# A change to a kernel

A Trainium2 kernel in raw Bass. Each change is traced through the code before it is run; then its result is given, and at the end why.

## The inputs

From the reference program:

~~~python
D_MODEL = 1024
BATCH = 1
SEQ = 256
DEPTH = 2
D_FF = 2816
FFN_RESIDUAL_SCALE = 0.5
EPS = 1e-6
BLOCK_Q = 128
A_WIDTH = 512
A_CONV = 3
B_WIDTH = 512
B_CONV = 31
C_HEADS = 4
C_QK_DIM = 64
C_V_DIM = 2 * C_QK_DIM
C_QK_WIDTH = C_HEADS * 2 * C_QK_DIM
C_V_WIDTH = C_HEADS * C_V_DIM
D_HEADS = 8
D_HEAD_DIM = 64
D_WIDTH = D_HEADS * D_HEAD_DIM
N_BRANCHES = 4
IN_SPLITS = (A_WIDTH, A_WIDTH, A_WIDTH,
             2 * B_WIDTH,
             C_QK_WIDTH, C_QK_WIDTH, C_V_WIDTH,
             D_WIDTH, D_WIDTH, D_WIDTH, D_HEADS,
             N_BRANCHES * D_MODEL)
IN_WIDTH = sum(IN_SPLITS)
GRID_W = 64
ROPE_THETA = 10000.0
HEAD_DIM = 64
BLOCK = 128
WINDOW = 128
A_HEADS = 6
A_KV_HEADS = 2
B_HEADS = 6
B_KV_HEADS = 2
C_NOPE = 64
C_ROPE = 32
C_V = 64
C_Q_RANK = 192
C_KV_RANK = 128
A_W = A_HEADS * HEAD_DIM
A_KV_W = A_KV_HEADS * HEAD_DIM
B_W = B_HEADS * HEAD_DIM
B_KV_W = B_KV_HEADS * HEAD_DIM
C_W = C_HEADS * C_V
MIX_W = A_W + B_W + C_W
IN_COLS = 2656
def setup_inputs(seed=0):
    out = dict(first_inputs(seed))
    for name, value in second_inputs(seed + 1).items():
        if name != "x":
            out[name + "_2"] = value
    return out
def setup_inputs(seed=0):
    import zlib
    import numpy as np
    out = dict(_drawn_inputs(seed))
    spreads = {}
    factors = {'b_conv_b': 2.764,
     'b_ln_b': 5.746,
     'c_lam_k2': 8.0,
     'norm_g_2': 8.0,
     'a_q_norm_2': 8.0,
     'a_k_norm_2': 8.0,
     'b_sink_2': 8.0,
     'c_q_norm_2': 8.0,
     'c_kv_norm_2': 8.0,
     'final_g_2': 2.676}
    for name, (base, spread) in spreads.items():
        noise = np.random.default_rng([zlib.crc32(name.encode()), seed]).standard_normal(out[name].shape)
        drawn = base * np.exp(spread * noise) if base else spread * noise
        out[name] = __import__('jax').numpy.asarray(drawn.astype(out[name].dtype))
    for name, factor in factors.items():
        out[name] = (out[name] * factor).astype(out[name].dtype)
    return out
~~~

## The kernel

This version passes the check below. Parts that the changes do not touch are left out, as marked.

~~~python
from contextlib import ExitStack
import numpy as np
import concourse.bass as bass
from concourse import mybir
ALU = mybir.AluOpType
ACT = mybir.ActivationFunctionType
AX = mybir.AxisListType.X
F32 = mybir.dt.float32
F32R = mybir.dt.float32r
BF16 = mybir.dt.bfloat16
P = 128
T = 256
NT = T // P
D = 1024
KD = D // P
FF = 2816
EPS = 1e-6
DEPTH = 2
HID = 512
KH = HID // P
CW = 2048
RING = 3
SLOTS = 5
AHEAD = 3
GF = T
NG = FF // GF
A_CONV = 3
B_CONV = 31
MASKED = -1e30
FFN_CH = 3 * NG
COLS_CH = 23
MERGE_CH = 24
WO_CH = 4
AT_FFN1 = 0
AT_COLS = AT_FFN1 + FFN_CH
AT_MERGE = AT_COLS + COLS_CH
AT_WO = AT_MERGE + MERGE_CH
AT_FFN2 = AT_WO + WO_CH
LAYER_CH = AT_FFN2 + FFN_CH
BLOCK1_CH = DEPTH * LAYER_CH
Z_AQ, Z_AK, Z_AV, Z_CQ, Z_CKV, Z_CKR, Z_BQ, Z_BK, Z_BV, Z_W = 0, 384, 512, 640, 832, 960, 992, 1376, 1504, 1632
Z_CHUNKS = [192, 192, 256, 192, 160, 192, 192, 256]
assert sum(Z_CHUNKS) == Z_W
Z_CH = len(Z_CHUNKS)
AT_UQ = Z_CH + 2
AT_UKV = AT_UQ + 1
GATES = (Z_CH, Z_CH + 1, AT_UKV + 1, AT_UKV + 2)
AT_WOUT = GATES[-1] + 1
LAYER2_CH = AT_WOUT + 4
STREAM_CH = BLOCK1_CH + DEPTH * LAYER2_CH
TOTAL_CH = STREAM_CH + RING
UQ_W, UKV_W, QR = 384, 512, 192
# ... lines 53 to 65 left out
CST = {}
# ... lines 67 to 70 left out
CST_W = _at
CST2 = CST["win"][0]
COLS = (14, 15, 0, 2, 1, 3, 22, 4, 5, 6, 7, 8, 9, 10, 11, 12, 13, 16, 17, 18, 19, 20, 21)
BRANCH = (0, 2, 3, 1)
V_PAIRS = (14, 20)
Z_PAIRS = {"lat": (3, 4), "aq": (0, 1), "kv": (2, 7), "bq": (5, 6)}
HCOLS = (("lat", 0), ("lat", 1), ("aq", 0), ("aq", 1), ("uq", 0), ("ukv", 0), ("kv", 0), ("kv", 1), ("bq", 0), ("bq", 1),
         ("gate", 3), ("gate", 0), ("gate", 1), ("gate", 2))
OUT_ORDER = (3, 0, 1, 2)
# ... lines 80 to 96 left out
LOAD = load_order()
# ... lines 98 to 105 left out
        at = l * LAYER_CH + AT_MERGE
        for j in range(8):
            a = at + 6 * BRANCH[j // 2] + 3 * (j % 2)
            for half in range(2):
                wide[at + 3 * j + half] = (a, a + 1, half, 256, 256)
    for l in range(DEPTH):
        at = BLOCK1_CH + l * LAYER2_CH
        for p, (name, half) in enumerate(HCOLS):
            if name in Z_PAIRS:
                a, b = Z_PAIRS[name]
                wide[at + p] = (at + a, at + b, half, Z_CHUNKS[a], Z_CHUNKS[b])
    return wide
WIDE = wide_chunks()
def wide_count(c):
    return sum(1 for x in WIDE if x <= c and WIDE[x][2] == 0)
def landed_counts():
    totals, counts = [0] * SLOTS, []
    for c in range(STREAM_CH):
        totals[c % SLOTS] += 32 if c in WIDE else 16
        counts.append(totals[c % SLOTS])
    return counts
LANDED = landed_counts()
GROUPS1 = 8
def mix_steps():
    before = {}
    def at(slot, *step):
        before.setdefault(slot, []).append(step)
    for tap in range(B_CONV):
        at(4 + tap * 30 // B_CONV, "conv", tap, 0)
        at(6 + tap * 28 // B_CONV, "conv", tap, 1)
    for tap, s in enumerate((12, 13, 14)):
        at(s, "a_conv", tap)
    at(15, "a_split")
    at(35, "ln_stats")
    at(35, "ln_apply")
    at(37, "ln_back")
    at(40, "ln_silu")
# ... lines 143 to 164 left out
        for half in range(2):
# ... lines 166 to 175 left out
MIX = mix_steps()
COLS_V = (2, 3, 6, 7)
COLS_A = tuple(i for i in COLS if i not in COLS_V)
HYB_V = tuple(i for name, i in HCOLS if name == "gate")
HYB_A = tuple((name, t) for name, i in HCOLS if name != "gate" and i == 0 for t in range(NT))
def chunk_width(c):
    if c in WIDE:
        return 4 * (WIDE[c][3] + WIDE[c][4])
    i = LOAD[c] - BLOCK1_CH
    if i < 0:
        return CW
    i %= LAYER2_CH
    if i < Z_CH:
        return KD * Z_CHUNKS[i]
    return {AT_UQ: 2 * UQ_W, AT_UKV: UKV_W}.get(i, CW)
# ... lines 191 to 193 left out
    before = {}
    def at(slot, *step):
        before.setdefault(int(2 * slot), []).append(step)
# ... lines 197 to 224 left out
    for half in range(2 * AT_WOUT + 4):
# ... lines 226 to 232 left out
HYB = hybrid_steps()
def steps_before(steps, step, kind):
    return sum(1 for x in steps[:steps.index(step)] if x[0] == kind)
def program(nc, stream, x_in, pre_gain, post_gain, par1, par2, cst_in, out):
    ctx = ExitStack()
    with ctx:
        def sb(name, shape, dt=F32):
            return ctx.enter_context(nc.sbuf_tensor(name, shape, dt))
        def sem(name):
            return ctx.enter_context(nc.semaphore(name))
        whi = sb("whi", [P, SLOTS, CW], F32R)
        at = nc.sbuf_base
        sb("slots", [P, SLOTS, CW])
        raw = nc.alloc_sbuf_tensor_at("raw", [P, SLOTS, CW], F32, offset=at)
        wlo = nc.alloc_sbuf_tensor_at("wlo", [P, SLOTS, CW], F32R, offset=at)
        h = sb("h", [P, NT, D])
        xhi = sb("xhi", [P, KD, T], F32R)
        xlo = sb("xlo", [P, KD, T], F32R)
# ... lines 251 to 256 left out
        gpre = sb("gpre", [P, D])
# ... lines 258 to 270 left out
        ps = ctx.enter_context(nc.psum_tensor("ps", [P, 8, 512], F32))
        def area(a, n):
            return mix[:, a:a + n]
# ... lines 274 to 279 left out
        PB = T + B_CONV - 1
        PA = T + A_CONV - 1
# ... lines 282 to 298 left out
        def yview(i):
            return yar[:, i, :].rearrange("p (m t) -> p m t", m=KH)
# ... lines 301 to 313 left out
        def cs(name):
            a, b = CST[name]
            return cst[:, a:b] if b <= CST2 else cst[:, a - CST2 + P:b - CST2 + P]
        ident = cs("ident")
        dist = cs("dist").rearrange("p (t k) -> p t k", t=NT)
        mask = cs("mask").rearrange("p (t k) -> p t k", t=NT)
        win = cs("win").rearrange("p (t k) -> p t k", t=NT)
        rope = cs("rope").rearrange("p (t k) -> p t k", t=NT)
        def pr1(name):
            a, b = PAR1[name]
            return p1[:, a:b]
        def pr2(name):
            a, b = PAR2[name]
            return p2[:, a:b]
        def acc(t):
            return ps[:, 4 + 2 * t:6 + 2 * t, :].rearrange("p a n -> p (a n)")
        score1 = ps[:, 4:6, :].rearrange("p m (i k) -> p i m k", i=2)
        def bank(b):
            return ps[:, b, :]
        def banks(b, n):
            return ps[:, b:b + n, :].rearrange("p a n -> p (a n)")
        landed = [sem(f"landed{i}") for i in range(SLOTS)]
        hi_ready = sem("hi_ready")
        lo_v = sem("lo_v")
        used = sem("used")
        cst_in_s = sem("cst_in")
        ident_in = sem("ident_in")
        x_in_s = [sem(f"x_in{t}") for t in range(NT)]
        gpre_in = sem("gpre_in")
        gpost_in = sem("gpost_in")
        par_in = sem("par_in")
        setup = sem("setup")
        h_ready = sem("h_ready")
        sq_done = sem("sq_done")
        rq_ready = sem("rq_ready")
        rs_ready = sem("rs_ready")
        xn_ready = sem("xn_ready")
        acc_done = sem("acc_done")
        xt_done = sem("xt_done")
        xhi_done = sem("xhi_done")
        x_ready = sem("x_ready")
        silu_done = sem("silu_done")
# ... lines 356 to 410 left out
        cum = nc.dram_tensor("cum", (DEPTH, 8 * T), F32, kind="Internal").ap()
        block = ctx.enter_context(nc.Block())
        def layer1(l):
            return l * LAYER_CH
        def layer2(l):
            return BLOCK1_CH + l * LAYER2_CH
        def cols_taken(eng, l, i):
            if i in COLS_V:
                eng.wait_ge(evac_v, l * len(COLS_V) + COLS_V.index(i) + 1)
            else:
                eng.wait_ge(evac_a, l * len(COLS_A) + COLS_A.index(i) + 1)
        def hyb_taken(eng, l, name, i):
            if name == "gate":
                eng.wait_ge(evac_v, l * len(HYB_V) + (DEPTH * len(COLS_V) + HYB_V.index(i) + 1))
            else:
                eng.wait_ge(evac_a, l * len(HYB_A) + (DEPTH * len(COLS_A) + HYB_A.index((name, i)) + 1))
        def group1(g):
            w, hp = g // 4, g % 2
            return w, (g % 4 // 2 if w == 0 else 1 - g % 4 // 2), hp
        def flip1(i):
            return (0, i) if i < 2 else (1, 3 - i)
        def group(g):
            if g < 2:
                return 2, g, 0, 4
            return (g - 2) // 4, (g - 2) % 4 // 2, g % 2, 3
        def flip2(j):
            return (2, 3, 0, 1)[j // 2], j % 2
        def hyb_free(eng, l, p, b):
            users = [x for x in range(p) if HCOLS[x][0] != "gate" or x % 2 == b]
            if users:
                name, i = HCOLS[users[-1]]
                hyb_taken(eng, l, name, i if name == "gate" else b)
        def score2(g):
            return ps[:, 4:6, :].rearrange("p a (e k) -> p (a e) k", e=2)
        def prob2(g):
            return prob
        def acc_bank(X, t):
            return 4 * t if X >= 3 * DEPTH else 4 + 2 * t
        def turn_bank(X, t):
            return 6 - 4 * t if X > 3 * DEPTH else 4 + 2 * t
        def merged_bank(half, t):
            return (6, 0)[half] + t
        def hbuf(g):
            return 2 if g == NG - 1 else g % 2
        def acc_complete(eng, X, ch, t, n):
            if t and n:
                chunk_used(eng, ch)
            else:
                eng.wait_ge(acc_done, X * 3 + (2 * t + n + 1))
        def chunk_used(eng, ch):
            eng.wait_ge(used, ch + 1)
        @block.sync
        def _(sp):
            for t in range(NT):
                sp.dma_start(h[:, t, :], x_in[t]).then_inc(x_in_s[t], 16)
            for c in range(STREAM_CH):
                if c >= SLOTS:
                    sp.wait_ge(used, c - SLOTS + 1)
                s, w = c % SLOTS, chunk_width(c)
                if c in WIDE:
                    a, b, half, na, nb = WIDE[c]
                    for i, (src, n, o) in enumerate(((a, na, 0), (b, nb, na))):
                        part = stream[src][:, 4 * half * n:4 * half * n + 4 * n]
                        if na == nb:
                            sp.dma_start(raw[:, s, 4 * n * i:4 * n * i + 4 * n], part).then_inc(landed[s], 16)
                        else:
                            sp.dma_start(raw[:, s, 0:w].rearrange("p (k n) -> p k n", k=4)[:, :, o:o + n],
                                         part.rearrange("p (k n) -> p k n", k=4)).then_inc(landed[s], 16)
                else:
                    sp.dma_start(raw[:, s, 0:w], stream[LOAD[c]][:, 0:w]).then_inc(landed[s], 16)
            for t in range(NT):
                for hf in range(2):
                    half = slice(hf * 512, (hf + 1) * 512)
                    sp.wait_ge(xn_ready, 16 * DEPTH + 2 * t + hf + 1)
                    sp.dma_start(out[t][:, half], xn[:, t, half]).then_inc(out_done, 16)
            sp.wait_ge(out_done, 16 * 2 * NT)
        @block.gpsimd
        def _(pool):
            pool.memset(epst[:, :], EPS)
            pool.memset(halft[:, :], -0.5)
            pool.drain()
            def rsqrt(i, n, w, t, add=True, at=0):
                pool.wait_ge(rq_ready, i * 2 + (n + 1))
                if add:
                    pool.tensor_tensor(rtmp[:, t, at:at + w], rq[:, t, at:at + w], epst[:, 0:w], ALU.add)
                    pool.drain()
                pool.tensor_tensor(rs[:, t, at:at + w], rtmp[:, t, at:at + w], halft[:, 0:w], ALU.pow).then_inc(rs_ready, 1)
            def pair(i, w, add=True, at=0):
                for t in range(NT):
                    rsqrt(i, t, w, t, add, at)
            def norms(i):
                for t in range(NT):
                    rsqrt(i + t, 0, 1, t, False)
                    rsqrt(i + t, 1, 1, t, False)
            pair(0, 1, False)
            for l in range(DEPTH):
                norms(l * 8 + 1)
                for step in MIX:
                    kind = step[0]
                    if kind == "ln_stats":
                        pair(l * 8 + 4, 1, False)
                    elif kind == "o_norm":
                        rsqrt(l * 8 + 3, step[1], 4, step[1])
                norms(l * 8 + 5)
                norms(l * 8 + 7)
            for l in range(DEPTH):
                pair(l * 3 + (8 * DEPTH + 1), 2, True, 8)
                pair(l * 3 + (8 * DEPTH + 2), 8, False)
                pair(l * 3 + (8 * DEPTH + 3), 1, False)
        @block.scalar
        def _(act):
            A = act.activation
            def split(ch):
                if ch >= STREAM_CH:
                    return
                s = ch % SLOTS
                act.wait_ge(landed[s], LANDED[ch])
                w = chunk_width(ch)
                A(whi[:, s, 0:w], raw[:, s, 0:w], ACT.Copy).then_inc(hi_ready, 1)
            def square(src, t, n, col):
                A(tmp[:, n * 512:(n + 1) * 512], src, ACT.Square, scale=1.0 / 32,
                  accum_out=rq[:, t, col + n:col + n + 1]).then_inc(sq_done, 1)
                act.drain()
            def squares_acc(X, ch, t, n):
                acc_complete(act, X, ch - 1, t, n)
                square(bank(acc_bank(X, t) + n), t, n, 0)
            def squares_h(X, t):
                for n in range(2):
                    act.wait_ge(h_ready, X * 4 + (2 * t + n + 1))
                    square(h[:, t, n * 512:(n + 1) * 512], t, n, 2)
            def turned(X, t):
                for hf in range(2):
                    act.wait_ge(xt_done, X * 4 + (2 * t + hf + 1))
                    A(xhi[:, 4 * hf:4 * hf + 4, t * P:(t + 1) * P],
                      bank(turn_bank(X, t) + hf).rearrange("p (k n) -> p k n", k=4), ACT.Copy).then_inc(xhi_done, 1)
            def gains(X):
                act.dma_start(gpre[:, :], pre_gain[X + 1].partition_broadcast(P)).then_inc(gpre_in, 16)
                if X < 3 * DEPTH:
                    act.dma_start(gpost[:, :], post_gain[X].partition_broadcast(P)).then_inc(gpost_in, 16)
            def boundary(X, ch, post, last=False):
                split(ch)
# ... lines 552 to 569 left out
            def ffn(ch, f):
                def silu_of(g, c):
                    chunk_used(act, c)
                    if g:
                        act.wait_ge(prod_done, f * NG + g)
                    A(silu, bank(0), ACT.Silu).then_inc(silu_done, 1)
                def hidden(g):
                    if g == 0:
                        act.wait_ge(ht_done, f + 1)
                        src = bank(2)
                    else:
                        act.wait_ge(prod_done, f * NG + g + 1)
                        src = prod
                    A(hhi[hbuf(g)].rearrange("p m t -> p (m t)"), src, ACT.Copy).then_inc(hhi_done, 1)
                silu_of(0, ch)
                split(ch + 3)
                split(ch + 4)
                for g in range(1, NG - 2):
                    c = ch + 3 * g - 1
                    silu_of(g, c)
                    split(c + 3)
                    if g == 1:
                        hidden(0)
                    split(c + 4)
                    hidden(g)
                    split(c + 5)
                for g in (NG - 2, NG - 1):
                    c = ch + FFN_CH - 7 + 2 * (g - (NG - 2))
                    silu_of(g, c)
                    split(c + 3)
                    hidden(g)
                    split(c + 4)
            act.dma_start(gpre[:, :], pre_gain[0].partition_broadcast(P)).then_inc(gpre_in, 16)
            act.dma_start(cst[:, 0:P], cst_in[:, 0:P]).then_inc(ident_in, 16)
            for t in range(NT):
                act.wait_ge(x_in_s[t], 16)
                for n in range(2):
                    square(h[:, t, n * 512:(n + 1) * 512], t, n, 2)
            act.dma_start(gpost[:, :], post_gain[0].partition_broadcast(P)).then_inc(gpost_in, 16)
            act.dma_start(cst[:, P:CST2], cst_in[:, P:CST2]).then_inc(cst_in_s, 16)
            split(0)
            split(1)
            turned(0, 0)
            turned(0, 1)
            split(2)
            act.dma_start(gpre[:, :], pre_gain[1].partition_broadcast(P)).then_inc(gpre_in, 16)
            for l in range(DEPTH):
                ch = layer1(l)
                if l:
                    act.wait_ge(h_ready, (l * 3 - 1) * 4 + 1)
                act.dma_start(p1, par1[l]).then_inc(par_in, 16)
                ffn(ch + AT_FFN1, l * 2)
                boundary(l * 3, ch + AT_COLS, True)
                def merged_high(half):
                    for t in range(NT):
                        act.wait_ge(mt_done, l * 4 + (2 * half + t + 1))
                        A(mhi[:, half * 4:half * 4 + 4, t * P:(t + 1) * P],
                          bank(merged_bank(half, t)).rearrange("p (k n) -> p k n", k=4), ACT.Copy,
                          scale=0.5).then_inc(mh_done, 1)
                act.wait_ge(lam_prod, l + 1)
                A(lamb[:, 2:4], lamb[:, 0:2], ACT.Exp).then_inc(lam_exp, 1)
                for step in MIX:
                    kind = step[0]
                    if kind == "cols":
# ... lines 634 to 637 left out
                        if i in (14, 15, 21):
                            for t in {14: (0,), 15: (1,), 21: (0, 1)}[i]:
                                if t == 0:
                                    act.wait_ge(wide_done, wide_count(c))
                                else:
                                    chunk_used(act, c)
                                A(vtok[:, i // 21, t, :], bank(t if i < 20 else 1 - t), ACT.Copy).then_inc(evac_a, 1)
                        elif i == 20:
                            pass
# ... lines 647 to 650 left out
                        elif i in (4, 5):
                            chunk_used(act, c)
                            A(a_c[:, 2 * (i - 4):2 * (i - 4) + 2, :].rearrange("p m t -> p (m t)"), src,
                              ACT.Copy).then_inc(evac_a, 1)
                        elif i in (8, 9):
                            chunk_used(act, c)
                            A(a_b[:, 2 * (i - 8):2 * (i - 8) + 2, :].rearrange("p m t -> p (m t)"), src,
                              ACT.Copy).then_inc(evac_a, 1)
                        elif i == 22:
                            chunk_used(act, c)
                            A(fbuf[0:8, 760:1016], src[0:8, 0:T], ACT.Copy).then_inc(evac_a, 1)
                        elif 10 <= i < 22:
                            w, r = (i - 10) // 6, (i - 10) % 6
# ... lines 664 to 668 left out
                            dst = qk[:, 2 * w + r // 2, 2 * (r % 2):2 * (r % 2) + 2, :]
                            A(dst.rearrange("p m t -> p (m t)"), src, ACT.Copy).then_inc(evac_a, 1)
                        split(c + AHEAD)
                    elif kind == "gate":
# ... lines 673 to 691 left out
                    elif kind == "a_split":
                        act.wait_ge(mixa_done, l + 1)
                        A(yhi[0], acc_a, ACT.Copy).then_inc(ahi_done, 1)
                    elif kind == "ln_back":
                        act.wait_ge(lnt_done, l * 3 + 3)
# ... lines 697 to 701 left out
                    elif kind == "ln_split":
                        act.wait_ge(lnp_ready, l + 1)
                        A(yhi[1].rearrange("p m t -> p (m t)"), ln_v, ACT.Copy, scale=0.5).then_inc(bhi_done, 1)
                    elif kind == "f_log":
                        act.wait_ge(f_abs, l + 1)
# ... lines 707 to 712 left out
                    elif kind == "f_load":
                        act.wait_ge(sc_done, l * 8 + 4)
                        act.dma_start(decay.rearrange("p e k -> p (e k)"),
                                      cum[l].partition_broadcast(P)).then_inc(f_loaded, 16)
                    elif kind == "scores":
                        g = step[1]
# ... lines 719 to 724 left out
                    elif kind == "turn":
# ... lines 726 to 728 left out
                        A(probT[:, 0:n, :].rearrange("p a q -> p (a q)"), banks(6, 2)[:, 0:n * P],
                          ACT.Copy).then_inc(pt_ready, 1)
                    elif kind == "o_norm":
                        t = step[1]
# ... lines 733 to 738 left out
                    elif kind == "flip":
# ... lines 740 to 742 left out
                        A(yhi[2 + w][:, :, t * P:(t + 1) * P], bank(7).rearrange("p (m t) -> p m t", m=KH),
                          ACT.Copy).then_inc(oh_done, 1)
                merged_high(1)
                split(ch + AT_WO + WO_CH - 1)
# ... lines 747 to 752 left out
            for l in range(DEPTH):
                ch = layer2(l)
                X = l + 3 * DEPTH
# ... lines 756 to 758 left out
                for step in HYB:
# ... lines 760 to 849 left out
                    elif kind == "turn":
# ... lines 851 to 855 left out
                        A(probT[:, 0:2 * ne, :].rearrange("p a q -> p (a q)"), banks(6, 2)[:, 0:2 * ne * P],
                          ACT.Copy).then_inc(pt_ready, 1)
                    elif kind == "o_gate":
                        n = step[1]
                        br = (2, 0, 1)[n]
                        m0, m1 = 3 * br, min(3 * br + 3, KD)
                        act.wait_ge(of_ready, l * 3 + (2 * DEPTH + n + 1))
                        A(mhi[:, m0:m1, :], gT[:, m0:m1, :], ACT.Copy).then_inc(oh_done, 1)
                boundary(X, ch + LAYER2_CH, False, l == DEPTH - 1)
        @block.vector
        def _(dve):
            TT, TS, STT = dve.tensor_tensor, dve.tensor_scalar, dve.scalar_tensor_tensor
            def split(ch):
                if ch >= STREAM_CH:
                    return
                s = ch % SLOTS
                dve.wait_ge(hi_ready, ch + 1)
                w = chunk_width(ch)
                TT(wlo[:, s, 0:w], raw[:, s, 0:w], whi[:, s, 0:w].bitcast(F32), ALU.subtract).then_inc(lo_v, 1)
            def mean_square(n, t, col):
                dve.wait_ge(sq_done, n)
                STT(out=rtmp[:, t, 0:1], in0=rq[:, t, col:col + 1], scalar=EPS, in1=rq[:, t, col + 1:col + 2], op0=ALU.add,
                    op1=ALU.add).then_inc(rq_ready, 1)
            def normed(t, n):
                dve.wait_ge(rs_ready, n)
                for hf in range(2):
                    half = slice(hf * 512, (hf + 1) * 512)
                    STT(out=xn[:, t, half], in0=h[:, t, half], scalar=rs[:, t, 0:1], in1=gpre[:, half],
                        op0=ALU.mult, op1=ALU.mult).then_inc(xn_ready, 1)
            def low(X, t, hf):
                dve.wait_ge(xhi_done, X * 4 + (2 * t + hf + 1))
                sl = (slice(None), slice(4 * hf, 4 * hf + 4), slice(t * P, (t + 1) * P))
                TT(xlo[sl], bank(turn_bank(X, t) + hf).rearrange("p (k n) -> p k n", k=4), xhi[sl].bitcast(F32),
                   ALU.subtract).then_inc(x_ready, 1)
            def boundary(X, i, q, ch, share=None, last=False):
                split(ch)
                if share:
                    split(ch + 1)
                    dve.wait_ge(gpost_in, X * 16 + 16)
                dve.wait_ge(gpre_in, X * 16 + 32)
                for t in range(NT):
                    for n in range(2):
# ... lines 898 to 928 left out
            def ffn(ch, f):
                def up(c, g):
                    dve.wait_ge(silu_done, f * NG + g + 1)
                    chunk_used(dve, c)
                    TT(prod, silu, bank(1), ALU.mult).then_inc(prod_done, 1)
                def hidden(g):
                    dve.wait_ge(hhi_done, f * NG + g + 1)
                    src = prod if g else bank(2)
                    TT(hlo[hbuf(g)].rearrange("p m t -> p (m t)"), src,
                       hhi[hbuf(g)].rearrange("p m t -> p (m t)").bitcast(F32), ALU.subtract).then_inc(h2_ready, 1)
                    dve.drain()
                up(ch + 1, 0)
                split(ch + 3)
                split(ch + 4)
                for g in range(1, NG - 2):
                    c = ch + 3 * g - 1
                    split(c + 3)
                    if g == 1:
                        hidden(0)
                    up(c + 1, g)
                    split(c + 4)
                    hidden(g)
                    split(c + 5)
                for g in (NG - 2, NG - 1):
                    c = ch + FFN_CH - 7 + 2 * (g - (NG - 2))
                    split(c + 3)
                    up(c + 1, g)
                    hidden(g)
                    split(c + 4)
            dve.memset(small[:, :, :], 0.0)
            dve.drain()
            dve.sem_inc(setup, 1)
            for t in range(NT):
                mean_square(2 * t + 2, t, 2)
                if t == 0:
                    dve.wait_ge(gpre_in, 16)
                    dve.wait_ge(x_in_s[0], 16)
                    dve.wait_ge(x_in_s[1], 16)
                normed(t, t + 1)
            split(0)
            split(1)
            for t in range(NT):
                low(0, t, 0)
                low(0, t, 1)
            split(2)
            for l in range(DEPTH):
                ch = layer1(l)
                ffn(ch + AT_FFN1, l * 2)
                boundary(l * 3, l * 8 + 1, 4 + l * 24, ch + AT_COLS, 0.5)
                dve.wait_ge(cst_in_s, 16)
                dve.wait_ge(par_in, l * 16 + 16)
                lam = pr1("lam").rearrange("p (a c d) -> p a c d", a=2, c=2)
                TT(tmp[:, 0:128].rearrange("p (a d) -> p a d", a=2), lam[:, :, 0, :], lam[:, :, 1, :], ALU.mult)
                dve.drain()
                dve.tensor_reduce(lamb[:, 0:2], tmp[:, 0:128].rearrange("p (a d) -> p a d", a=2), AX,
                                  ALU.add).then_inc(lam_prod, 1)
                TS(pr1("b_conv"), pr1("b_conv"), 0.5, None, ALU.mult)
                dve.wait_ge(lam_exp, l + 1)
                STT(out=lamb[:, 4:5], in0=lamb[:, 3:4], scalar=-1.0, in1=lamb[:, 2:3], op0=ALU.mult, op1=ALU.add)
                dve.drain()
                STT(out=lamb[:, 5:6], in0=lamb[:, 4:5], scalar=-1.0, in1=pr1("lam_init"), op0=ALU.mult,
                    op1=ALU.subtract)
                def merged_low(half):
                    for t in range(NT):
                        dve.wait_ge(mh_done, l * 4 + (2 * half + t + 1))
                        cut = (slice(None), slice(half * 4, half * 4 + 4), slice(t * P, (t + 1) * P))
                        STT(out=mlo[cut], in0=bank(merged_bank(half, t)).rearrange("p (k n) -> p k n", k=4), scalar=0.5,
                            in1=mhi[cut].bitcast(F32), op0=ALU.mult, op1=ALU.subtract).then_inc(m_ready, 1)
                dve.memset(pad_a[:, :, 0:A_CONV - 1], 0.0)
                dve.memset(pad_b[:, :, 0:B_CONV - 1], 0.0)
                dve.drain()
                for step in MIX:
# ... lines 1001 to 1070 left out
                    elif kind == "a_split":
                        dve.wait_ge(ahi_done, l + 1)
                        TT(ylo[0], acc_a, yhi[0].bitcast(F32), ALU.subtract).then_inc(ya_ready, 1)
                        dve.drain()
                    elif kind == "ln_stats":
# ... lines 1076 to 1092 left out
                    elif kind == "ln_split":
                        dve.wait_ge(bhi_done, l + 1)
                        STT(out=ylo[1].rearrange("p m t -> p (m t)"), in0=ln_v, scalar=0.5,
                            in1=yhi[1].rearrange("p m t -> p (m t)").bitcast(F32), op0=ALU.mult,
                            op1=ALU.subtract).then_inc(yb_ready, 1)
                        dve.drain()
                    elif kind == "f_turn":
# ... lines 1100 to 1200 left out
            for l in range(DEPTH):
                ch = layer2(l)
                X = l + 3 * DEPTH
                R = 16 * DEPTH
# ... lines 1205 to 1207 left out
                    def cut(v):
                        return v.rearrange("p h (s c n) -> p h s c n", s=sub, c=2)
# ... lines 1210 to 1218 left out
                def rotate(x, heads, tab, sub, n):
                    w = heads * sub * 2 * n
                    turn_pair(x, thb[:, 0:w].rearrange("p (h d) -> p h d", h=heads),
                              tmp[:, 0:w].rearrange("p (h d) -> p h d", h=heads), heads, tab, sub, n)
                    dve.drain()
                for step in HYB:
# ... lines 1225 to 1306 left out
                    elif kind == "scores":
# ... lines 1308 to 1312 left out
                        G = 8 * DEPTH + g + 1
# ... lines 1314 to 1361 left out
        def _(pe):
            def ready(ch):
                pe.wait_ge(lo_v, ch + 1)
            def mm3(dst, lh, ll, rh, rl, first, last):
                pe.matmul(dst, lh, rh, start=first, stop=False)
                pe.matmul(dst, lh, rl, start=False, stop=False)
                return pe.matmul(dst, ll, rh, start=False, stop=last)
            def wts(part, s, k):
                return part[:, s, :].rearrange("p (k n) -> p k n", k=k)
            def features(ch, b, halves=(0, 1)):
                s = ch % SLOTS
                wh, wl = wts(whi, s, KD), wts(wlo, s, KD)
                for m in halves:
                    for k in range(KD):
                        ins = mm3(ps[:, b, m * T:(m + 1) * T], wh[:, k, m * P:(m + 1) * P], wl[:, k, m * P:(m + 1) * P],
                                  xhi[:, k, :], xlo[:, k, :], k == 0, k == KD - 1)
                if 1 in halves:
                    ins.then_inc(used, 1)
            def tokens(ch, b, w, halves=(0, 1)):
                s = ch % SLOTS
                for t in halves:
                    for k in range(KD):
                        o = k * w
                        ins = mm3(ps[:, b, t * w:(t + 1) * w], xhi[:, k, t * P:(t + 1) * P], xlo[:, k, t * P:(t + 1) * P],
                                  whi[:, s, o:o + w], wlo[:, s, o:o + w], k == 0, k == KD - 1)
                if 1 in halves:
                    ins.then_inc(used, 1)
            def wide_k(part, c, k):
                na, nb = WIDE[c][3:]
                w = part[:, c % SLOTS, 0:4 * (na + nb)]
                if na == nb:
                    return w.rearrange("p (j k n) -> p k j n", j=2, k=4)[:, k]
                return w.rearrange("p (k n) -> p k n", k=4)[:, k]
            def wide_bank(b, c):
                na, nb = WIDE[c][3:]
                if na == nb:
                    return bank(b)[:, 0:2 * na].rearrange("p (j n) -> p j n", j=2)
                return bank(b)[:, 0:na + nb]
            def wide_tokens(c, b, t):
                half = WIDE[c][2]
                for k in range(4):
                    kk = 4 * half + k
                    ins = mm3(wide_bank(b, c), xhi[:, kk, t * P:(t + 1) * P], xlo[:, kk, t * P:(t + 1) * P],
                              wide_k(whi, c, k), wide_k(wlo, c, k), kk == 0, kk == KD - 1)
                if t:
                    ins.then_inc(used, 1)
                elif half:
                    ins.then_inc(wide_done, 1)
            def wide_entry(c, X):
                for t in range(NT):
# ... lines 1412 to 1414 left out
                    for j in range(2):
                        if t == 0:
                            ready(c + j)
                        pe.wait_ge(xhi_done, X * 4 + (2 * t + j + 1))
                        for k in range(4):
                            kk = 4 * j + k
                            pe.matmul(dst, xhi[:, kk, rows_], wide_k(whi, c + j, k), start=(kk == 0), stop=False)
                            pe.matmul(dst, xhi[:, kk, rows_], wide_k(wlo, c + j, k), start=False, stop=False)
                    for j in range(2):
                        pe.wait_ge(x_ready, X * 4 + (2 * t + j + 1))
                        for k in range(4):
                            kk = 4 * j + k
                            ins = pe.matmul(dst, xlo[:, kk, rows_], wide_k(whi, c + j, k), start=False,
                                            stop=(kk == KD - 1))
                        if t:
                            ins.then_inc(used, 1)
                    if t == 0:
                        ins.then_inc(wide_done, 1)
            def rows(ch, lh, ll, first):
                s = ch % SLOTS
                wh, wl = wts(whi, s, 2), wts(wlo, s, 2)
                for k in range(2):
                    for t in range(NT):
                        for n in range(2):
                            ins = mm3(ps[:, 4 + 2 * t + n, :], lh[:, k, t * P:(t + 1) * P], ll[:, k, t * P:(t + 1) * P],
                                      wh[:, k, n * 512:(n + 1) * 512], wl[:, k, n * 512:(n + 1) * 512],
                                      first and k == 0, False)
                ins.then_inc(used, 1)
            def turns(X, t):
                for k in range(KD):
                    if k % 4 == 0:
                        pe.wait_ge(xn_ready, X * 4 + (2 * t + k // 4 + 1))
                    ins = pe.transpose(bank(turn_bank(X, t) + k // 4)[:, k % 4 * P:(k % 4 + 1) * P],
                                       xn[:, t, k * P:(k + 1) * P], ident)
                    if k % 4 == 3:
                        ins.then_inc(xt_done, 1)
            def rows_of(X, ch, lh, ll, t, final, first, last=False):
# ... lines 1452 to 1463 left out
                if t:
                    ins.then_inc(used, 1)
            def rows_tail(X, chs, lhs, lls, wait):
                for t in range(NT):
                    for j, (ch, lh, ll) in enumerate(zip(chs, lhs, lls)):
                        if t == 0:
                            ready(ch)
                            wait(j)
                        rows_of(X, ch, lh, ll, t, ch is chs[-1], False)
            def token_pair(ch, X, w):
                for t in range(NT):
                    if t:
                        turns(X, 1)
                    rows_ = slice(t * P, (t + 1) * P)
                    for j in range(2):
                        if t == 0:
                            ready(ch + j)
                        s = (ch + j) % SLOTS
                        dst = ps[:, j, t * w:(t + 1) * w]
                        for k in range(KD):
                            if j == 0 and k % 4 == 0:
                                pe.wait_ge(xhi_done, X * 4 + (2 * t + k // 4 + 1))
                            pe.matmul(dst, xhi[:, k, rows_], whi[:, s, k * w:(k + 1) * w], start=(k == 0), stop=False)
                            pe.matmul(dst, xhi[:, k, rows_], wlo[:, s, k * w:(k + 1) * w], start=False, stop=False)
                    for j in range(2):
                        s = (ch + j) % SLOTS
                        dst = ps[:, j, t * w:(t + 1) * w]
                        for k in range(KD):
                            if j == 0 and k % 4 == 0:
                                pe.wait_ge(x_ready, X * 4 + (2 * t + k // 4 + 1))
                            ins = pe.matmul(dst, xlo[:, k, rows_], whi[:, s, k * w:(k + 1) * w], start=False,
                                            stop=(k == KD - 1))
                        if t:
                            ins.then_inc(used, 1)
            def ffn(ch, f, X):
                token_pair(ch, X, GF)
                ready(ch + 2)
                pe.wait_ge(silu_done, f * NG + 1)
                features(ch + 2, 0)
                pe.wait_ge(prod_done, f * NG + 1)
                for m in range(2):
                    for t in range(NT):
                        ins = pe.transpose(bank(2)[:, m * T + t * P:m * T + (t + 1) * P],
                                           prod[:, t * GF + m * P:t * GF + (m + 1) * P], ident)
                ins.then_inc(ht_done, 1)
                ready(ch + 3)
                features(ch + 3, 1)
                ready(ch + 4)
                pe.wait_ge(h2_ready, f * NG + 1)
                rows(ch + 4, hhi[0], hlo[0], True)
                def gate_up(c, g):
                    ready(c)
                    pe.wait_ge(silu_done, f * NG + g)
                    features(c, 0)
                    ready(c + 1)
                    pe.wait_ge(prod_done, f * NG + g)
                    features(c + 1, 1)
                for g in range(2, NG - 2):
                    c = ch + 3 * g - 1
                    gate_up(c, g)
                    ready(c + 2)
                    pe.wait_ge(h2_ready, f * NG + g)
                    rows(c + 2, hhi[hbuf(g - 1)], hlo[hbuf(g - 1)], False)
                c = ch + FFN_CH - 7
                gate_up(c, NG - 2)
                gate_up(c + 2, NG - 1)
                tail = [hbuf(g) for g in range(NG - 3, NG)]
                rows_tail(X, [c + 4, c + 5, c + 6], [hhi[b] for b in tail], [hlo[b] for b in tail],
                          lambda j: pe.wait_ge(h2_ready, f * NG + (NG - 2 + j)))
# ... lines 1533 to 1535 left out
            for l in range(DEPTH):
# ... lines 1537 to 1540 left out
                def turn_merged(half):
                    for t in range(NT):
                        for k in range(4):
                            ins = pe.transpose(bank(merged_bank(half, t))[:, k * P:(k + 1) * P],
                                               merged[:, t, half * 512 + k * P:half * 512 + (k + 1) * P], ident)
                        ins.then_inc(mt_done, 1)
                for step in MIX:
                    kind = step[0]
                    if kind == "cols":
# ... lines 1550 to 1562 left out
                        if i == 22:
                            s = c % SLOTS
                            for k in range(KD):
                                w = slice(k * 256, k * 256 + 8)
                                ins = mm3(bank(p % 2)[0:8, 0:T], whi[:, s, w], wlo[:, s, w], xhi[:, k, :], xlo[:, k, :],
                                          k == 0, k == KD - 1)
                            ins.then_inc(used, 1)
                        else:
                            features(c, p % 2)
# ... lines 1572 to 1582 left out
                    elif kind == "out":
# ... lines 1584 to 1598 left out
                        for t in range(NT):
                            rows_ = slice(t * P, (t + 1) * P)
                            for k in range(KH):
                                ins = mm3(bank(2 + t), yhi[b][:, k, rows_], ylo[b][:, k, rows_], wh[:, k, :], wl[:, k, :],
                                          k == 0, k == KH - 1)
                        ins.then_inc(used, 1)
                    elif kind == "m_turn":
                        pe.wait_ge(mrg_done, l * 8 + 7)
# ... lines 1607 to 1696 left out
            for l in range(DEPTH):
                ch = layer2(l)
                X = l + 3 * DEPTH
# ... lines 1700 to 1832 left out
    def put(name, a):
        c[:, CST[name][0]:CST[name][1]] = a.reshape(P, -1)
# ... lines 1835 to 1842 left out
    def tables(pos, dim):
        inv = np.float32(10000.0) ** (-np.arange(0, dim, 2, dtype=np.float32) / np.float32(dim))
        ang = pos.astype(np.float32)[:, None] * inv[None, :]
        ang = np.concatenate([ang, ang], axis=-1)
        sign = np.concatenate([-np.ones(dim // 2), np.ones(dim // 2)]).astype(np.float32)
        return np.cos(ang), np.sin(ang) * sign
# ... lines 1849 to 1856 left out
def pack(w):
    kt = w.shape[0] // P
    a = w.reshape(kt, P, w.shape[1]).transpose(1, 0, 2).reshape(P, -1)
    out = np.zeros((P, CW), np.float32)
    out[:, :a.shape[1]] = a
    return out
def layout(i):
    chunks = []
    def ffn(l, n):
        g, u, d = (i[f"ffn{n}_w_{x}"][l] for x in ("gate", "up", "down"))
        def cut(w, k):
            chunks.append(pack(w[:, k * GF:(k + 1) * GF]))
        def down(k):
            chunks.append(pack(d[k * GF:(k + 1) * GF, :]))
        cut(g, 0)
        cut(u, 0)
        for k in range(1, NG):
            cut(g, k)
            cut(u, k)
            down(k - 1)
        down(NG - 1)
# ... lines 1878 to 1920 left out
def kernel(**inputs):
# ... lines 1922 to 1949 left out
    args = [nc.dram_tensor(k, v.shape, mybir.dt.from_np(v.dtype), kind="ExternalInput").ap() for k, v in arrays.items()]
    args.append(nc.dram_tensor("out", (NT, P, D), F32, kind="ExternalOutput").ap())
# ... lines 1952 to 1955 left out
~~~

## The check

Each version is built for the chip and then run in the instruction-level simulator with its race detector on. The run must end, and the outputs must be finite and agree with the reference within bounds. A version can fail by a data race, a semaphore race, a deadlock, NaN or inf, wrong values, a read of memory that it has not written, or a refusal by the build. The simulator fills memory that was never written with NaN and refuses most reads of bytes that still belong to an earlier tile. The race detector takes semaphore waits and drains, with what follows from them, as order. Queue order serves between TensorE's matmuls and transposes, except in the row-tile case below; on another engine it does not order a compute instruction's write after an earlier compute instruction's read, whatever the distance. It also counts as data races, when nothing orders them, two engines on one PSUM bank and 32-partition quadrant, reads included; two matmuls from different row tiles of one tiling mode into one bank and quadrant; and two Pool instructions in which different Q7 cores both read or both write the same 16 partitions, the cores being counted from each operand's start partition. A wait on an engine's compute instruction covers its earlier compute instructions. Most reads of SBUF or PSUM bytes last written under another tensor's name are refused, padding included.

## Change 1, to the kernel above

~~~diff
--- before.py
+++ after.py
@@ -334,6 +334,9 @@
             return ps[:, b:b + n, :].rearrange("p a n -> p (a n)")
         landed = [sem(f"landed{i}") for i in range(SLOTS)]
         hi_ready = sem("hi_ready")
+        first_in = sem("first_in")
+        hi_half = sem("hi_half")
+        lo_half = sem("lo_half")
         lo_v = sem("lo_v")
         used = sem("used")
         cst_in_s = sem("cst_in")
@@ -461,9 +464,13 @@
             eng.wait_ge(used, ch + 1)
         @block.sync
         def _(sp):
-            for t in range(NT):
-                sp.dma_start(h[:, t, :], x_in[t]).then_inc(x_in_s[t], 16)
-            for c in range(STREAM_CH):
+            sp.dma_start(h[:, 0, :], x_in[0]).then_inc(x_in_s[0], 16)
+            sp.dma_start(gpre[:, :], pre_gain[0].partition_broadcast(P)).then_inc(gpre_in, 16)
+            sp.dma_start(h[:, 1, :], x_in[1]).then_inc(x_in_s[1], 16)
+            for half in range(2):
+                cut = slice(half * CW // 2, (half + 1) * CW // 2)
+                sp.dma_start(raw[:, 0, cut], stream[LOAD[0]][:, cut]).then_inc((first_in, landed[0])[half], 16)
+            for c in range(1, STREAM_CH):
                 if c >= SLOTS:
                     sp.wait_ge(used, c - SLOTS + 1)
                 s, w = c % SLOTS, chunk_width(c)
@@ -599,19 +606,22 @@
                     split(c + 3)
                     hidden(g)
                     split(c + 4)
-            act.dma_start(gpre[:, :], pre_gain[0].partition_broadcast(P)).then_inc(gpre_in, 16)
             act.dma_start(cst[:, 0:P], cst_in[:, 0:P]).then_inc(ident_in, 16)
             for t in range(NT):
                 act.wait_ge(x_in_s[t], 16)
                 for n in range(2):
                     square(h[:, t, n * 512:(n + 1) * 512], t, n, 2)
+            for half in range(2):
+                cut = slice(half * CW // 2, (half + 1) * CW // 2)
+                if half:
+                    turned(0, 0)
+                act.wait_ge((first_in, landed[0])[half], 16)
+                A(whi[:, 0, cut], raw[:, 0, cut], ACT.Copy).then_inc((hi_half, hi_ready)[half], 1)
+            turned(0, 1)
+            split(1)
+            split(2)
             act.dma_start(gpost[:, :], post_gain[0].partition_broadcast(P)).then_inc(gpost_in, 16)
             act.dma_start(cst[:, P:CST2], cst_in[:, P:CST2]).then_inc(cst_in_s, 16)
-            split(0)
-            split(1)
-            turned(0, 0)
-            turned(0, 1)
-            split(2)
             act.dma_start(gpre[:, :], pre_gain[1].partition_broadcast(P)).then_inc(gpre_in, 16)
             for l in range(DEPTH):
                 ch = layer1(l)
@@ -965,11 +975,15 @@
                     dve.wait_ge(x_in_s[0], 16)
                     dve.wait_ge(x_in_s[1], 16)
                 normed(t, t + 1)
-            split(0)
-            split(1)
+            for half in range(2):
+                cut = slice(half * CW // 2, (half + 1) * CW // 2)
+                dve.wait_ge((hi_half, hi_ready)[half], 1)
+                TT(wlo[:, 0, cut], raw[:, 0, cut], whi[:, 0, cut].bitcast(F32),
+                   ALU.subtract).then_inc((lo_half, lo_v)[half], 1)
             for t in range(NT):
                 low(0, t, 0)
                 low(0, t, 1)
+            split(1)
             split(2)
             for l in range(DEPTH):
                 ch = layer1(l)
@@ -1495,8 +1509,35 @@
                                             stop=(k == KD - 1))
                         if t:
                             ins.then_inc(used, 1)
+            def first_part(c, t, part, x, ks, waits=()):
+                for w in waits:
+                    pe.wait_ge(*w)
+                for k in ks:
+                    ins = pe.matmul(ps[:, c, t * GF:(t + 1) * GF], x[:, k, t * P:(t + 1) * P],
+                                    part[:, c, k * GF:(k + 1) * GF], start=(part is whi and x is xhi and k == 0),
+                                    stop=(x is xlo and k == KD - 1))
+                return ins
+            def first_pair():
+                low_k, high_k, all_k = range(4), range(4, KD), range(KD)
+                first_part(0, 0, whi, xhi, low_k, [(hi_half, 1), (xhi_done, 1)])
+                first_part(0, 0, whi, xhi, high_k, [(hi_ready, 1), (xhi_done, 2)])
+                turns(0, 1)
+                first_part(0, 0, wlo, xhi, low_k, [(lo_half, 1)])
+                first_part(0, 0, wlo, xhi, high_k, [(lo_v, 1)])
+                first_part(0, 0, whi, xlo, all_k, [(x_ready, 2)])
+                first_part(0, 1, whi, xhi, all_k, [(xhi_done, 4)])
+                first_part(0, 1, wlo, xhi, all_k)
+                first_part(0, 1, whi, xlo, all_k, [(x_ready, 4)]).then_inc(used, 1)
+                for t in range(NT):
+                    first_part(1, t, whi, xhi, all_k, [(hi_ready, 2)])
+                    first_part(1, t, wlo, xhi, all_k, [(lo_v, 2)])
+                    ins = first_part(1, t, whi, xlo, all_k)
+                ins.then_inc(used, 1)
             def ffn(ch, f, X):
-                token_pair(ch, X, GF)
+                if X:
+                    token_pair(ch, X, GF)
+                else:
+                    first_pair()
                 ready(ch + 2)
                 pe.wait_ge(silu_done, f * NG + 1)
                 features(ch + 2, 0)
~~~

### Trace

1. The hunks, in order.
   - Semaphores: adds `first_in`, `hi_half` and `lo_half`.
   - Sync: issues h tile 0, `gpre` (moved here from scalar), h tile 1, then chunk 0 as two halves of `raw[:, 0, cut]`. The halves increment `first_in` and `landed[0]`. The chunk loop starts at 1.
   - Scalar: drops the first `gpre` load. Writes `whi[:, 0, cut]` in halves around `turned(0, 0)`, then `turned(0, 1)`, `split(1)`, `split(2)`. The `gpost` and `cst` loads move after these.
   - Vector: writes `wlo` slot 0 in halves, and moves `split(1)` after the four `low` calls.
   - Tensor: adds `first_part` and `first_pair`. They use banks 0 and 1, slots 0 and 1, and replace `token_pair` when X is 0.

2. Chunk 0 load. `half * CW // 2` gives columns 0:1024 and 1024:2048. `pack` lays out 8 k-blocks of GF = 256 columns, so the first half is k 0..3 and the second k 4..7. Does the split disturb `LANDED`? Chunk 0 is a plain FFN chunk, since the printed `WIDE` keys start at `AT_MERGE` or later, so `LANDED[0]` is 16. Only the second half increments `landed[0]`, by 16, and the first has its own semaphore. Chunk 5 then raises `landed[0]` to 32 as before. The Trainium skill's page on DMA warns against two in-flight DMAs sharing one semaphore; each half has its own here.

3. Can chunk 5 meet the wait of 16 on `landed[0]`? Sync holds chunk 5 behind `used >= 1`. That increment follows the last chunk 0 matmul, which sits behind PE's wait on `hi_ready` 1, and scalar raises that only after its `landed[0]` wait. The order is closed.

4. `raw` and `wlo` share bytes. Scalar reads `raw` 0:1024 after `first_in` 16 and increments `hi_half`. Vector waits `hi_half` 1, then overwrites those bytes as `wlo` 0:1024. Scalar may still be reading `raw` 1024:2048, which is disjoint. Vector's second subtract reads `raw` 1024:2048, not yet renamed, after `hi_ready` 1. Sync rewrites slot 0 only after `used` 1, which follows PE's waits on `lo_half` 1 and `lo_v` 1. Each half is therefore read under the name last written.

5. `gpre` now comes from sync, and the next load (`pre_gain[1]`) from scalar, both adding to `gpre_in`. Could the second load satisfy vector's wait of 16, or overwrite `gpre` under `normed`? Scalar reaches it after `turned(0, 1)`, which waits `xt_done` 3 and 4. PE raises those after `xn_ready` 3 and 4, which come from `normed(1, 2)`, after vector's `gpre_in` wait. So both the first load and its last reader precede the second. The later vector wait of 32 at X = 0 needs both loads.

6. The `gpost` and `cst` loads move later on scalar. Vector waits `gpost_in` 16 in its boundary and `cst_in_s` 16 after it. Scalar issues both loads before its `ffn`, and nothing that scalar waits for ahead of them comes from vector's boundary. The `ident` load keeps its place. PE's wait for it and its `turns(0, 0)` are in lines left out and unchanged; the old `token_pair` already waited for tile 0 without transposing it.

7. Walk for a deadlock.
   - Scalar: four squares, first half, `turned(0, 0)` on `xt_done` 1 and 2, second half, `turned(0, 1)` on `xt_done` 3 and 4, `split(1)`, `split(2)`.
   - PE: after `hi_half` 1 and `xhi_done` 1, then `hi_ready` 1 and `xhi_done` 2, it runs `turns(0, 1)`. Everything needed precedes `turned(0, 1)` on scalar, and `xn_ready` 3 and 4 precede vector's halves. So `xt_done` reaches 4.
   - Vector: its halves wait `hi_half` and `hi_ready`; its `low` calls wait `xhi_done` 1..4; then `hi_ready` 2 and 3. All come from scalar without anything later from vector.
   - PE then meets `lo_half` 1, `lo_v` 1, `x_ready` 2, `xhi_done` 4, `x_ready` 4, `hi_ready` 2 and `lo_v` 2.
   No cycle appears. Sync loads chunks 1..4 without waiting.

8. Reads in `first_part`. Trip 0 takes k 0..3 of `xhi` columns 0:128, written by `turned` at `xhi_done` 1, and `whi` columns 0:1024, covered by `hi_half`. Trip 1 takes k 4..7 under `xhi_done` 2 and `hi_ready` 1. The `wlo` trips wait `lo_half`, then `lo_v`. The `xlo` trip for token tile 0 waits `x_ready` 2, both halves. Token tile 1 waits `xhi_done` 4 and `x_ready` 4. Chunk 1 waits `hi_ready` 2 and `lo_v` 2. Every operand is ordered after its writer.

9. Accumulation flags. Does a second start in bank 0 destroy tile 0's open sum? The Trainium skill's page on PSUM says a first-matmul flag clears the written-bits of the whole bank in the written quadrants, and that a later non-first matmul then overwrites. Tile 0 occupies columns 0:256 and finishes with `xlo` k = 7 before tile 1 starts at columns 256:512. Its data stays, and nothing more is added to it. Start is true only for `whi`, `xhi`, k = 0; stop only for `xlo`, k = 7. Bank 1 goes tile by tile too. The products are whi·xhi, wlo·xhi and whi·xlo, as in `token_pair`; only the order changes.

10. PSUM conflicts. `turn_bank(0, t)` gives banks 4, 5 for tile 0 and 6, 7 for tile 1. While PE transposes into 6 and 7 inside tile 0's group, scalar and vector can be reading 4 and 5. Scalar reads bank 6 after `xt_done` 3 while PE may write 7. Vector's `low` on a bank waits for scalar's `xhi_done` of that bank. `rows` later writes banks 4..7; PE has by then waited `x_ready` 4, so all four `low` reads are done. Scalar's Silu reads bank 0 after `used` 1, while PE writes bank 1. Vector reads bank 1 after `used` 2. No bank is shared without order.

11. Counts for the rest. `used` is 1 after chunk 0 and 2 after chunk 1. `hi_ready` and `lo_v` each get one increment per chunk, from one engine, in chunk order; the extra halves use separate semaphores. So `ready(ch + 2)` still means 3. X counts four `xhi_done` increments per boundary, so X = 0 belongs to the first FFN alone and `first_pair`'s literal values apply once.

12. Legality. The half-width activation, the subtract and the fp32r matmuls keep the operand kinds of the replaced calls. The sync queue can issue the plain broadcast load. Three semaphores are added to the 256 on the core, of which some are reserved; the existing declarations are partly left out, and nothing printed reaches the limit.

13. No fault was found. The riskiest new access is the half-chunk handoff over the shared `raw`/`wlo` bytes, closed by `dve.wait_ge((hi_half, hi_ready)[half], 1)` and PE's waits on `lo_half` and `lo_v`. Next is `gpre_in`, fed by two queues, closed by the `xn_ready` to `xt_done` chain before scalar's load. The forecast is that the version passes.

Verdict before the run: it passes the check (chance of passing: 91 in 100).

### Result

The version passed the check. It also gave the right result on a Trainium2 chip.

## Why change 1 passed

A near version failed with a semaphore race:

~~~text
SemaphoreRace: Activation (I-785) waits for semaphore $100 landed0 >= 16, which can be met by SP (I-57) (incremented it to 16) and also by SP (I-58) (incremented it to 32): on hardware the wait may pass after either.
~~~

From that version to this one:

~~~diff
--- before.py
+++ after.py
@@ -122,5 +122,5 @@
     totals, counts = [0] * SLOTS, []
     for c in range(STREAM_CH):
-        totals[c % SLOTS] += 32 if c in WIDE or c == 0 else 16
+        totals[c % SLOTS] += 32 if c in WIDE else 16
         counts.append(totals[c % SLOTS])
     return counts
@@ -335,4 +335,5 @@
         landed = [sem(f"landed{i}") for i in range(SLOTS)]
         hi_ready = sem("hi_ready")
+        first_in = sem("first_in")
         hi_half = sem("hi_half")
         lo_half = sem("lo_half")
@@ -469,5 +470,5 @@
             for half in range(2):
                 cut = slice(half * CW // 2, (half + 1) * CW // 2)
-                sp.dma_start(raw[:, 0, cut], stream[LOAD[0]][:, cut]).then_inc(landed[0], 16)
+                sp.dma_start(raw[:, 0, cut], stream[LOAD[0]][:, cut]).then_inc((first_in, landed[0])[half], 16)
             for c in range(1, STREAM_CH):
                 if c >= SLOTS:
@@ -615,5 +616,5 @@
                 if half:
                     turned(0, 0)
-                act.wait_ge(landed[0], 16 * (half + 1))
+                act.wait_ge((first_in, landed[0])[half], 16)
                 A(whi[:, 0, cut], raw[:, 0, cut], ACT.Copy).then_inc((hi_half, hi_ready)[half], 1)
             turned(0, 1)
~~~

The place most easily broken is the handoff of chunk 0, which now arrives in `raw` as two DMAs. Scalar starts on the first half while the second may still be in flight, so the two waits must tell the two DMAs apart. The line that does so is `.then_inc((first_in, landed[0])[half], 16)`, paired with `act.wait_ge((first_in, landed[0])[half], 16)`.

In the near version both halves did `.then_inc(landed[0], 16)` and scalar waited `16 * (half + 1)`. The message names that wait: `landed0 >= 16` can be met by SP (I-57), which takes it to 16, and by SP (I-58), which takes it to 32. Likely these are the two half loads of chunk 0. The DMA page of the Trainium skill gives the reason on hardware: a DMA's 16 is collected from engines that finish independently, so early completions of a second DMA can fill the count before the first has landed. A wait of 16 could then pass over stale columns 0:1024; that was not run on the chip.

With `first_in`, each semaphore has one half load behind its wait of 16. `LANDED[0]` returns to 16, as `totals[c % SLOTS] += 32 if c in WIDE else 16` shows. Chunk 5, the next user of `landed[0]`, is held by `sp.wait_ge(used, c - SLOTS + 1)`.

The trace in hindsight. The forecast was right. Step 2 decided it, with step 3: each half load has its own semaphore, and chunk 5 cannot add to `landed[0]` until `used` reaches 1, which follows scalar's wait. The near version's message confirms that a shared semaphore was the real risk. One clause of step 10 is false, without harm: scalar cannot be reading banks 4 and 5 while PE runs `turns(0, 1)`, because PE has by then waited for `xhi_done` 2, which follows both of those reads; only vector's `low` reads can still overlap. Recounted: 2048 columns over 8 k-blocks of 256 puts k 0..3 in columns 0:1024, and `LANDED[0]` is 16.

Step 6 left PE's wait for `ident` and its `turns(0, 0)` to lines left out, and step 12 rested on declarations partly left out; the pass in the simulator and the right result on the chip settle both doubts for this run.

To carry over. When one DMA load is split so that a consumer can start on the first part, check that each part in flight raises its own semaphore, since a partial count on a shared one does not say which part has landed.
